# A change to a kernel

A Trainium2 kernel in Tile for eight cores. Each change is traced through the code before it is run; then its result is given, and at the end why.

## The inputs

From the reference program:

~~~python
D_MODEL = 1024
BATCH = 1
SEQ = 1024
DEPTH = 1
DN_HEAD_DIM = 128
DN_WIDTH = D_MODEL // 2
DN_HEADS = DN_WIDTH // DN_HEAD_DIM
SHORT_CONV = 4
GLA_VAL_DIM = 128
GLA_WIDTH = D_MODEL - DN_WIDTH
GLA_HEADS = GLA_WIDTH // GLA_VAL_DIM
GLA_KEY_DIM = GLA_VAL_DIM // 2
GLA_GATE_RANK = 16
GLA_TAU = 16.0
MIX_WIDTH = DN_WIDTH + GLA_WIDTH
IN_SPLITS = (DN_WIDTH, DN_WIDTH, DN_WIDTH, DN_WIDTH, DN_HEADS, DN_HEADS,
             GLA_HEADS * GLA_KEY_DIM, GLA_HEADS * GLA_KEY_DIM, GLA_WIDTH, GLA_WIDTH, GLA_GATE_RANK)
IN_WIDTH = sum(IN_SPLITS)
CHUNK = 64
D_FF = 2816
FFN_CONV = 3
ALPHA = (2.0 * DEPTH) ** 0.25
BETA_INIT = (8.0 * DEPTH) ** -0.25
EPS = 1e-6
kernel_name = "hybrid_deltanet_gla_convffn_deepnorm_adaln"
_first_inputs = setup_float32
_narrow_inputs = setup_float32
~~~

The reference program's inputs, by name, type and shape, before any split over the cores:

~~~text
x: bfloat16 [1, 1024, 1024]
c: bfloat16 [1, 1024]
ln0_g: bfloat16 [1024]
ln0_b: bfloat16 [1024]
w_ada: bfloat16 [1, 1024, 6144]
b_ada: bfloat16 [1, 6144]
w_in: bfloat16 [1, 1024, 3608]
dn_conv: bfloat16 [1, 4, 1536]
dn_a_log: bfloat16 [1, 4]
dn_dt_bias: bfloat16 [1, 4]
dn_norm_g: bfloat16 [1, 128]
gla_w_gate2: bfloat16 [1, 16, 256]
gla_b_gate: bfloat16 [1, 256]
gla_norm_g: bfloat16 [1, 128]
w_o: bfloat16 [1, 1024, 1024]
ln1_g: bfloat16 [1, 1024]
ln1_b: bfloat16 [1, 1024]
ffn_w_up: bfloat16 [1, 1024, 5632]
ffn_conv: bfloat16 [1, 3, 5632]
ffn_conv_b: bfloat16 [1, 5632]
ffn_w_down: bfloat16 [1, 2816, 1024]
ln2_g: bfloat16 [1, 1024]
ln2_b: bfloat16 [1, 1024]
~~~

## The kernel

This version passes the check below. Parts that the changes do not touch are left out, as marked.

~~~python
import numpy as np
import ml_dtypes
import concourse.bass as bass
from concourse import mybir
BF = mybir.dt.bfloat16
F32 = mybir.dt.float32
AF = mybir.ActivationFunctionType
ALU = mybir.AluOpType
AX = mybir.AxisListType
GROUPS = [list(range(8))]
ALPHA = 2.0 ** 0.25
EPS = 1e-6
NFF = 22
def input_shard_spec():
    r8 = ("core_a", "core_b", "hbm")
    hd = ("core_b", "hbm")
    return {
        "c": (None, r8),
        "w_ada": (None, r8, None),
        "dn_a_log": (None, hd),
        "gla_w_gate2": (None, None, hd),
        "gla_b_gate": (None, hd),
    }
LIMIT = 206 * 1024
LIFE = {
    "cf": (0, 1), "sumB": (4, 4), "st": (0, 0), "mv": (0, 0), "hst": (0, 0), "lnv": (0, 0), "rs": (0, 0), "th": (0, 0), "sumA": (0, 0), "t8": (0, 0), "hTh": (0, 1), "rhs2": (0, 2), "brow": (0, 1), "yd": (0, 1), "spd": (0, 1), "junk2": (4, 4), "tb": (4, 4), "sso": (4, 4), "ft": (4, 4), "ftl": (4, 4), "st2": (7, 7), "y2": (7, 7),  "id0": (0, 9), "dum": (0, 0), "acs": (0, 0), "cb": (0, 7), "wupA": (0, 6), "wupB": (1, 6), "wdn": (5, 7), "wo": (4, 5),
    "r0T": (0, 5), "zg": (3, 4), "g2b": (0, 9), "b2b": (0, 9), "gtb": (0, 9),
    "wada": (0, 3), "xs": (0, 0), "xh": (0, 0), "xn": (0, 0), "xnh": (0, 0), "xr": (0, 4), "hT": (0, 3),
    "v1": (0, 0), "v2": (0, 0), "v3": (0, 4), "wqkv": (0, 1), "wgqk": (0, 3), "wzvg": (0, 3), "wgt": (0, 0),
    "ng": (0, 3), "diag": (0, 3), "gT": (0, 1), "ya": (0, 0), "sp": (0, 1), "laU": (0, 1), "dec": (0, 1),
    "dinc": (0, 3), "dstr": (0, 2), "E1": (0, 1), "E2": (0, 3), "E3": (0, 3), "E4": (0, 3), "pre": (0, 3),
    "KT": (1, 3), "QT": (1, 3), "K": (1, 3), "Q": (1, 3), "V": (1, 3), "vg": (0, 4), "sz": (0, 1),
    "qdm": (0, 3), "qd": (0, 4), "qg": (0, 4), "kdm": (0, 3), "gkT": (0, 3), "gkd": (0, 3), "gat": (0, 4),
    "Sx": (1, 4), "gS": (1, 3), "gSb": (1, 4), "sq": (1, 2), "sqT": (1, 2), "szv": (0, 3), "ez": (3, 3), "orow": (3, 4), "dfT": (3, 4), "gSin": (2, 4), "rxg": (2, 4), "kd": (1, 3), "vk": (1, 3), "deG": (1, 3),
    "N": (2, 2), "att": (2, 4), "SP": (3, 4), "rx": (3, 4), "Sin": (4, 4), "junk": (4, 4), "oz": (4, 4),
    "send": (4, 4), "recv": (4, 4), "oT": (4, 5), "dgt": (0, 0),
    "vv": (5, 5), "ony": (5, 5), "mean": (5, 5), "msq": (5, 5), "var": (5, 5), "rstd": (5, 5), "xc": (5, 5), "xt": (5, 6),
    "h1": (5, 6), "x1T": (5, 7), "act": (6, 7), "x1": (7, 7), "y2": (7, 7), "fin": (7, 8), "allo": (8, 8),
    "X4": (2, 3), "u": (3, 4), "nw": (3, 3), "AT": (3, 3), "QeT": (3, 4), "QPT": (3, 4),
}
def _consts():
    i = np.arange(128)
    r, c = i[:, None], i[None, :]
    up = (r <= c).astype(np.float32)
    gt = (r > c).astype(np.float32)
    one = np.ones((128, 128), np.float32)
    mid = np.broadcast_to((r <= 63), (128, 128)).astype(np.float32)
    f32 = np.concatenate(
        [up, gt, one, -(up - mid) / 16.0, -up / 16.0, -gt / 16.0], axis=1
    ).astype(np.float32)
    ident = np.eye(128, dtype=np.float32)
    def bd(k):
        return ((r // k) == (c // k)).astype(np.float32)
    masks = [ident, up, (r < c).astype(np.float32), bd(8)]
    for k in (8, 16, 32, 64):
        masks.append(-(bd(2 * k) - bd(k)) * up)
    b16 = np.concatenate(masks, axis=1).astype(ml_dtypes.bfloat16)
    fl = np.zeros((8, 128, 2), np.float32)
    for p in range(8):
        fl[p, :, 0] = 1.0 if p >= 4 else 0.0
        fl[p, :, 1] = 1.0 if p > 0 else 0.0
    return f32, b16, fl
def kernel(tc, ins, outs):
    nc = tc.nc
    f32np, b16np, flnp = _consts()
    f32_d = nc.inline_tensor(f32np, name="cf32")
    b16_d = nc.inline_tensor(b16np, name="cb16")
    id_d = nc.inline_tensor(np.eye(128, dtype=np.float32).astype(ml_dtypes.bfloat16), name="cid")
    fl_d = nc.inline_tensor(flnp, name="cflag")
    pid = nc.partition_id()
    s = pid // 4
    h = pid % 4
    x = ins["x"][0]
    w_in = ins["w_in"][0].rearrange("(k p) n -> p k n", p=128)
    with tc.sbuf_pool(name="pers", bufs=1) as P, tc.psum_pool(name="ps", bufs=4) as PP:
        placed = []
        def ps(dt=F32, tag="mm"):
            return PP.tile([128, 2048 // (4 if dt == F32 else 2)], dt, name=tag, tag=tag)
        def pf(dt=F32):
            return ps(dt, "fl")
        def sb(name, shape, dt=BF, life=None):
            b, d = life or LIFE.get(name, (0, 9))
            n = 1
            for v_ in shape[1:]:
                n *= v_
            n = -(-n * (4 if dt == F32 else 2) // 32) * 32
            off = 0
            for o_, sz_, b_, d_ in sorted(placed):
                if b <= d_ and b_ <= d and off + n > o_ and o_ + sz_ > off:
                    off = o_ + sz_
            assert off + n <= LIMIT, (name, off, n, sorted(placed))
            placed.append((off, n, b, d))
            return P.tile(shape, dt, name=name, offset=off)
        cf = sb("cf", [128, 768], F32)
        cb = sb("cb", [128, 8, 128])
        ident = sb("id0", [128, 128])[:]
        flag = sb("flag", [128, 2], F32)
        U, LG, ONE = cf[:, 0:128], cf[:, 128:256], cf[:, 256:384]
        UMU = cf[:, 384:640]
        LG16 = cf[:, 640:768]
        m_inc, m_str, m_bd8 = cb[:, 1, :], cb[:, 2, :], cb[:, 3, :]
        halfm = sb("halfm", [128, 8], F32)
        halfp = sb("halfp", [128, 4], F32)
        epst = sb("epst", [128, 1], F32)
        wupA = sb("wupA", [128, 4, 5632])
        wupB = sb("wupB", [128, 4, 5632])
        wdn = sb("wdn", [128, NFF, 1024])
        wo = sb("wo", [128, 8, 1024])
        r0T = sb("r0T", [128, 8, 130])
# ... lines 110 to 115 left out
        def after(inst, others):
            inst = getattr(inst, "ins", inst)
            for o_ in others:
                tc.add_manual_dep(inst, getattr(o_, "ins", o_).name, mybir.DependencyInfo(mybir.DependencyClass.NoSync, mybir.DependencyReason.DATA), reason="table order")
        def table(name, others):
            after(nc.scalar.preload_act_table_set(name), others)
        exps, silus = [], []
        table("natural_log_exp_and_others", [])
        wada = sb("wadaA", [128, 2048], life=(0, 0))
        wadaB = sb("wada", [128, 4096])
        ccol = sb("ccol", [128, 1])
        xs = sb("xs", [128, 4, 1024])
        xh = sb("xh", [5, 1024])
        v1 = sb("v1", [64, 128])
        v1b = sb("v1b", [108, 128], life=(0, 0))
        v2 = sb("v2", [88, 128])
        v3 = sb("v3", [44, 128])
# ... lines 133 to 140 left out
        ng = sb("ng", [128, 2, 128])
        q1, q2 = nc.sync, nc.scalar
        def rows(name):
            return ins[name].rearrange("o (j p) -> (o j) p", p=128) if len(ins[name].shape) == 2 else ins[name].rearrange("(j p) -> j p", p=128)
        nc.gpsimd.memset(halfm[:], -0.5)
        nc.gpsimd.memset(halfp[:], 0.5)
        nc.gpsimd.memset(epst[:], EPS)
        dum = sb("dum", [128, 512])
        nc.vector.memset(dum[:], 0.0)
# ... lines 150 to 158 left out
        q1.dma_start(out=xh[0:3, :], in_=x[509:512, :])
        q1.dma_start(out=xh[3:5, :], in_=x[bass.ds((pid * 128 + 1022) % 1024, 2), :])
        for c in range(2):
            q1.dma_start(out=xs[:, c, :], in_=x[bass.ds(s * 512 + c * 128, 128), :])
# ... lines 163 to 168 left out
        q2.dma_start(out=ident, in_=id_d[:, :])
        def warm(n, src=None):
            pt = pf()
            for _ in range(n):
                nc.tensor.matmul(pt[:], dum[:, 0:128], dum[:] if src is None else src, start=True, stop=True)
        warm(8)
        b_adaT = cv1[:, 0:48]
        g0, b0 = cv1[:, 48:56], cv1[:, 56:64]
        g1, b1 = cv1[:, 64:72], cv1[:, 72:80]
        fcb = cv1[:, 80:124]
        with tc.manual_schedule(engines={mybir.EngineType.PE, mybir.EngineType.DVE, mybir.EngineType.Activation}):
            ce = sb("ce", [128, 4], F32)
            cond = sb("cond", [128, 1])
            nc.scalar.activation(ce[:, 0:1], ccol[:], AF.Exp, scale=-1.0)
            nc.vector.tensor_scalar(ce[:, 1:2], ce[:, 0:1], 1.0, None, op0=ALU.add)
            nc.vector.reciprocal(ce[:, 2:3], ce[:, 1:2])
# ... lines 185 to 192 left out
            lnv = sb("lnv", [128, 4], F32)
            def act_stats(src, n, mean, ssq, sm):
                nc.scalar.activation(acs[0:n, :], src, AF.Identity, accum_out=sm)
                nc.scalar.activation(mean, sm, AF.Copy, scale=-1.0 / 1024)
                nc.scalar.activation(acs[0:n, :], src, AF.Square, bias=mean, accum_out=ssq)
            act_stats(xh[:], 5, hst[:, 0:1], hst[:, 1:2], hst[:, 2:3])
            nc.scalar.activation(hst[:, 3:4], hst[:, 1:2], AF.Ln, scale=1.0 / 1024, bias=epst[0:5])
            nc.scalar.activation(hst[:, 4:5], hst[:, 3:4], AF.Exp, scale=-0.5)
            nc.gpsimd.tensor_scalar(xnh[:], xh[:], hst[:, 0:1], hst[:, 4:5], op0=ALU.add, op1=ALU.mult)
            def ada(j0, j1, name, gate, gate2=None):
                n = j1 - j0
                pt = ps()
                for j in range(j0, j1):
                    nc.tensor.matmul(pt[:, j - j0:j - j0 + 1], (wada if j < 16 else wadaB)[:, (j % 16 if j < 16 else j - 16) * 128:(j % 16 if j < 16 else j - 16) * 128 + 128], cond[:], start=True, stop=True)
                mine = sb("mine" + name, [128, n], F32, life=(0, 5))
                every = sb("every" + name, [128, 8, n], F32, life=(0, 5))
                nc.vector.tensor_copy(mine[:], pt[:, 0:n])
                if gate2 is not None:
                    nc.vector.tensor_copy(gate2, mine[:, 0:1])
                with tc.collective(replica_groups=GROUPS, shared_outs=[every[:]], sems=1) as cc:
                    cc.remote_dma_broadcast_einops(every[:], mine[:], remote_sem=cc.sems[0], repeat="R p f -> S p R f")
                    if gate is not None:
                        nc.gpsimd.tensor_copy(gate, mine[:, 0:1])
                    cc.wait_inc(cc.sems[0], 16, acquire=[every[:]])
                return every
            for c in range(2):
                for i in range(2):
                    nc.vector.bn_stats(st[:, c, i, :], xs[:, c, i * 512:(i + 1) * 512])
                nc.vector.bn_aggr(mv[:, c, :], st[:, c, :, :])
            nc.scalar.activation(lnv[:, 0:2], mv[:, 0:2, 1:2].rearrange("p a o -> p (a o)"), AF.Ln, bias=epst[:])
            nc.scalar.activation(rs[:, 0:2], lnv[:, 0:2], AF.Exp, scale=-0.5)
            warm(4, xs[:, 0, 0:512])
            warm(4, xs[:, 1, 0:512])
# ... lines 226 to 236 left out
            q1.dma_start(out=alog[:], in_=ins["dn_a_log"][:, :].to_broadcast((128, 1)))
            q1.dma_start(out=flag[:], in_=fl_d[bass.ds(pid, 1), :, :].rearrange("o p f -> (o p) f"))
            q1.dma_start(out=wqkv[:, 0], in_=w_in[:, :, bass.ds(h * 128, 128)])
            q1.dma_start(out=wqkv[:, 2], in_=w_in[:, :, bass.ds(h * 128 + 1024, 128)])
            for i, off in enumerate((1536, 3080, 2568)):
                q1.dma_start(out=wzvg[:, :, i * 128:(i + 1) * 128], in_=w_in[:, :, bass.ds(h * 128 + off, 128)])
            q1.dma_start(out=cb[:], in_=b16_d.rearrange("p (a b) -> p a b", b=128))
# ... lines 244 to 252 left out
            for c in range(2):
                nc.vector.tensor_scalar(xn[:, c, :], xs[:, c, :], mv[:, c, 0:1], rs[:, c:c + 1], op0=ALU.subtract, op1=ALU.mult)
            act_stats(xs[:, 3, :], 128, mv[:, 3, 0:1], mv[:, 3, 1:2], lnv[:, 3:4])
            nc.scalar.activation(lnv[:, 2:3], mv[:, 2, 1:2], AF.Ln, bias=epst[:])
            nc.scalar.activation(rs[:, 2:3], lnv[:, 2:3], AF.Exp, scale=-0.5)
            nc.vector.tensor_scalar(xn[:, 2, :], xs[:, 2, :], mv[:, 2, 0:1], rs[:, 2:3], op0=ALU.subtract, op1=ALU.mult)
            nc.scalar.activation(lnv[:, 3:4], mv[:, 3, 1:2], AF.Ln, scale=1.0 / 1024, bias=epst[:])
            nc.scalar.activation(rs[:, 3:4], lnv[:, 3:4], AF.Exp, scale=-0.5)
            ptk = [ps(BF) for _ in range(4)]
            pwm = pf()
            def trn(c):
                for k in range(8):
                    nc.tensor.transpose(ptk[k // 2][:, (k % 2) * 512 + c * 128:(k % 2) * 512 + (c + 1) * 128], xn[:, c, k * 128:(k + 1) * 128], ident)
# ... lines 266 to 293 left out
            hTh = sb("hTh", [128, 8, 4])
            def bc8(ap, n):
                return ap.unsqueeze(2).to_broadcast((128, 8, n))
            for k in range(8):
                if k in (0, 3, 6):
                    nc.scalar.activation(hT[:, k, :], ptk[k // 2][:, (k % 2) * 512:(k % 2) * 512 + 512], AF.Identity, bias=B1[:, k:k + 1], scale=S1[:, k:k + 1])
                else:
                    nc.vector.tensor_scalar(hT[:, k, :], ptk[k // 2][:, (k % 2) * 512:(k % 2) * 512 + 512], S1[:, k:k + 1], B1[:, k:k + 1], op0=ALU.mult, op1=ALU.add)
            xhT = sb("xhT", [128, 8, 5], F32)
# ... lines 303 to 305 left out
            nc.vector.tensor_tensor(hTh[:, :, 0:3], th[:], bc8(B1[:], 3), op=ALU.add)
        def f4(t):
            return t.rearrange("p c f -> p (c f)")
        def bc4(m, n=128):
            return m.unsqueeze(1).to_broadcast((m.shape[0], 4, n))
        gT = sb("gT", [25, 512], F32)
        rhs2 = sb("rhs2", [25, 72], F32)
# ... lines 313 to 328 left out
        pre = sb("pre", [128, 3, 516])
        def proj(i):
            pt = pf()
            for k in range(8):
                nc.tensor.matmul(pt[:], wqkv[:, i, k, :], hT[:, k, :], start=k == 0, stop=k == 7)
            if i:
                nc.vector.tensor_copy(pre[:, i, 4:516], pt[:])
            else:
                nc.scalar.copy(pre[:, i, 4:516], pt[:])
        vg = sb("vg", [128, 4, 128])
        sz = sb("szv", [128, 4, 256])
        def zvg(c):
            pt = pf()
            for k in range(8):
                nc.tensor.matmul(pt[:, 0:384], hT[:, k, c * 128:(c + 1) * 128], wzvg[:, k, :], start=k == 0, stop=k == 7)
            nc.vector.tensor_copy(vg[:, c, :], pt[:, 256:384])
            silus.append(nc.scalar.activation(sz[:, c, :], pt[:, 0:256], AF.Silu))
        KT = sb("KT", [128, 512])
        QT = sb("QT", [128, 512])
        K = sb("K", [128, 4, 128])
        Q = sb("Q", [128, 4, 128])
        V = sb("V", [128, 4, 128])
        def convT(i, dT):
            pt = pf()
            for j in range(4):
                nc.tensor.matmul(pt[:], diag[:, 3 * j + i, :], pre[:, i, 1 + j:513 + j], start=j == 0, stop=j == 3)
            silus.append(nc.scalar.activation(dT[:], pt[:], AF.Silu))
        def convR(i, dR):
            pt = pf()
            for c in range(4):
                for j in range(4):
                    nc.tensor.matmul(pt[:, c * 128:(c + 1) * 128], pre[:, i, 1 + j + 128 * c:129 + j + 128 * c], diag[:, 3 * j + i, :], start=j == 0, stop=j == 3)
            silus.append(nc.scalar.activation(f4(dR[:]), pt[:], AF.Silu))
        ssn = sb("ssn", [128, 2, 4], F32)
        rn = sb("rn", [128, 2, 4], F32)
# ... lines 364 to 368 left out
        with tc.manual_schedule(engines={mybir.EngineType.PE}):
# ... lines 370 to 380 left out
            nea = sb("nea", [128, 1], F32)
            exps.append(nc.scalar.activation(nea[:], alog[:], AF.Exp))
            nc.scalar.activation(yd[:], pyd[:, 0:32], AF.Abs)
            nc.scalar.activation(yd[:], yd[:], AF.Exp, scale=-1.0)
            nc.scalar.activation(yd[:], yd[:], AF.Ln, bias=1.0)
            nc.vector.scalar_tensor_tensor(f4(spd[:]), pyd[:, 0:32], 0.0, yd[:], op0=ALU.max, op1=ALU.add)
            la = sb("la", [128, 4], F32)
# ... lines 388 to 401 left out
            for c in range(4):
                nc.tensor.matmul(py4[:, c, :], gT[:, c * 128:(c + 1) * 128], rhs2[:, 0:64], start=True, stop=True)
            ya = sb("ya", [128, 256], F32, life=(0, 1))
            sp = sb("sp", [128, 4, 64], F32, life=(0, 1))
            nc.scalar.activation(ya[:], py[:, 0:256], AF.Abs)
            nc.scalar.activation(ya[:], ya[:], AF.Exp, scale=-1.0)
            nc.scalar.activation(ya[:], ya[:], AF.Ln, bias=1.0)
            nc.vector.scalar_tensor_tensor(f4(sp[:]), py[:, 0:256], 0.0, ya[:], op0=ALU.max, op1=ALU.add)
            proj(0)
# ... lines 411 to 420 left out
            dstr = sb("dstr", [128, 4, 128])
            exps.append(nc.scalar.activation(f4(dec[:]), pd[:], AF.Exp))
            exps.append(nc.scalar.activation(beta[:], lb[:], AF.Exp, scale=-1.0))
            exps.append(nc.scalar.activation(eG[:], pe[:, 0:12], AF.Exp))
            nc.vector.tensor_tensor(dstr[:], dec[:], bc4(m_str), op=ALU.mult)
# ... lines 426 to 448 left out
            for c in range(4):
                cc_ = slice(c * 128, (c + 1) * 128)
                nc.tensor.matmul(pkk[:, cc_], KT[:, cc_], KT[:, cc_], start=True, stop=True)
            nc.vector.tensor_scalar(ssn[:, 0, :], pss[:, 0:4], EPS, None, op0=ALU.add)
            nc.vector.reciprocal(cs[:], ssn[:, 0, :])
            nc.vector.tensor_tensor(cs[:], cs[:], beta[:], op=ALU.mult)
            N = sb("N", [128, 4, 128])
# ... lines 456 to 460 left out
        for c in range(4):
            nc.tensor.matmul(pss[:, 4 + c:5 + c], sqT[:, 1, c * 128:(c + 1) * 128], onb[:], start=True, stop=True)
        nc.vector.tensor_scalar(ssn[:, 1, :], pss[:, 4:8], EPS, None, op0=ALU.add)
        def nt(name):
            return sb(name, [128, 4, 128], life=LIFE.get(name, (2, 2)))
        ib = bc4(ident)
        ib2 = ident.unsqueeze(1).to_broadcast((128, 2, 128))
        T = {n: nt(n) for n in ("Nd", "NdT", "INdT", "N2", "A2", "N2T", "A4", "WT", "X0", "XT0", "Z0", "X1", "XT1", "X4")}
# ... lines 469 to 480 left out
        for i in range(4):
            for g in range(2):
                nc.gpsimd.tensor_tensor(Nl[i][:, 2 * g:2 * g + 2, :], N[:, 2 * g:2 * g + 2, :], cb[:, 4 + i, :].unsqueeze(1).to_broadcast((128, 2, 128)), op=ALU.mult)
            if i == 0:
                nc.gpsimd.tensor_tensor(f4(rn[:]), f4(ssn[:]), halfm[:, 0:8], op=ALU.pow)
        nc.gpsimd.tensor_tensor(ri[:], ssn[:, 0, :], rk, op=ALU.mult)
        def mm(g, lhs, rhs, eye=False):
            pt = ps()
            for i in range(2):
                c = 2 * g + i
                o_ = pt[:, i * 128:(i + 1) * 128]
                if eye:
                    nc.tensor.matmul(o_, ident, ident, start=True, stop=False)
                nc.tensor.matmul(o_, lhs[:, c, :], rhs[:, c, :], start=not eye, stop=True)
            return pt[:, 0:256].rearrange("p (c f) -> p c f", f=128)
        def inv(g):
            sl = slice(2 * g, 2 * g + 2)
            A, D = nc.scalar.copy, nc.vector.tensor_copy
            E, F = (A, D) if g == 0 else (D, A)
            nc.vector.tensor_tensor(T["Nd"][:, sl], N[:, sl], m_bd8.unsqueeze(1).to_broadcast((128, 2, 128)), op=ALU.mult)
            yield
            pt = ps(BF)
            for i in range(2):
                nc.tensor.transpose(pt[:, i * 128:(i + 1) * 128], T["Nd"][:, 2 * g + i, :], ident)
            v = pt[:, 0:256].rearrange("p (c f) -> p c f", f=128)
            A(T["NdT"][:, sl], v)
            nc.vector.tensor_tensor(T["INdT"][:, sl], ib2, v, op=ALU.subtract)
            yield
            p2 = mm(g, T["NdT"], T["Nd"])
            p2t = mm(g, T["Nd"], T["NdT"])
            A(T["N2"][:, sl], p2)
            D(T["N2T"][:, sl], p2t)
            nc.vector.tensor_tensor(T["A2"][:, sl], T["N2"][:, sl], ib2, op=ALU.add)
            yield
            p4 = mm(g, T["N2T"], T["N2"], True)
            pw = mm(g, T["A2"], T["INdT"])
            E(T["A4"][:, sl], p4)
            F(T["WT"][:, sl], pw)
            yield
            px = mm(g, T["WT"], T["A4"])
            pxt = mm(g, T["A4"], T["WT"])
            E(T["XT0"][:, sl], pxt)
            F(T["X0"][:, sl], px)
            yield
            for i in range(4):
                pz = mm(g, Nl[i], T["XT%d" % i], True)
                E(T["Z%d" % i][:, sl], pz)
                yield
                if i < 3:
                    pxt = mm(g, T["X%d" % i], T["Z%d" % i])
                    E(T["XT%d" % (i + 1)][:, sl], pxt)
                px = mm(g, T["Z%d" % i], T["X%d" % i])
                F(T["X%d" % (i + 1)][:, sl], px)
                yield
        qdm = sb("qdm", [64, 4, 128])
# ... lines 536 to 545 left out
        gSb = sb("gSb", [64, 4, 128])
        def filler():
            pq = pf()
            for k in range(8):
# ... lines 550 to 565 left out
            yield
        def run(gens):
            while gens:
                for g in list(gens):
                    try:
                        next(g)
                    except StopIteration:
                        gens.remove(g)
# ... lines 574 to 583 left out
        for c in range(4):
            zvg(c)
        table("natural_log_exp_and_others", silus)
        run([filler()])
        for c in range(4):
            if c:
                nc.gpsimd.tensor_tensor(Pg[:, c:c + 1], Pg[:, c - 1:c], E3[:, c - 1, 127:128], op=ALU.mult)
            else:
                nc.gpsimd.memset(Pg[:, 0:1], 1.0)
        nc.gpsimd.tensor_tensor(br[:], beta[:], rk, op=ALU.mult)
# ... lines 594 to 602 left out
        X = T["X4"]
# ... lines 604 to 613 left out
        AT = nt("AT")
        QeT = nt("QeT")
        pu = []
        for c in range(4):
            pt = ps()
            nc.tensor.matmul(pt[:, 0:256], X[:, c, :], vk[:, c, :], start=True, stop=True)
            nc.scalar.activation(nw[:, c, :], pt[:, 128:256], AF.Identity, scale=nbr[:, c:c + 1])
            nc.vector.tensor_scalar(u[:, c, :], pt[:, 0:128], br[:, c:c + 1], None, op0=ALU.mult)
            nc.gpsimd.tensor_scalar(deG[:, c, :], ident, eG[:, c:c + 1], None, op0=ALU.mult)
# ... lines 623 to 628 left out
        for c in range(1, 4):
            nc.vector.scalar_tensor_tensor(gS[:, c, :], gS[:, c - 1, :], E3[:, c, 127:128], pgs[0:64, c * 128:(c + 1) * 128], op0=ALU.mult, op1=ALU.add)
            if c < 3:
                nc.scalar.copy(gSb[:, c, :], gS[:, c, :])
            else:
                nc.scalar.copy(Sx[0:64, 128:256], gS[:, c, :])
        pkq = pf()
        for c in range(4):
            cc_ = slice(c * 128, (c + 1) * 128)
            nc.tensor.matmul(pkq[:, cc_], KT[:, cc_], QT[:, cc_], start=True, stop=True)
        SP = sb("SP", [128, 3, 256])
        for c in range(4):
# ... lines 641 to 644 left out
            elif c < 3:
                nc.tensor.matmul(pt[:, 0:128], AT[:, c, :], SP[:, c - 1, 0:128], start=False, stop=True)
                nc.tensor.matmul(pt[:, 128:256], AT[:, c, :], SP[:, c - 1, 128:256], start=True, stop=True)
            else:
                nc.tensor.matmul(pt[:, 0:128], AT[:, c, :], SP[:, c - 1, 0:128], start=False, stop=True)
            if c < 3:
                nc.vector.tensor_copy(SP[:, c, :], pt[:, 0:256])
            else:
                nc.vector.tensor_copy(Sx[:, 0:128], pt[:, 0:128])
            nc.scalar.activation(att[:, c, :], pkq[:, c * 128:(c + 1) * 128], AF.Identity, scale=rk[:, c:c + 1])
        rx = sb("rx", [128, 12, 256])
        nc.gpsimd.memset(rx[:, 0:4, :], 0.0)
        with tc.collective(replica_groups=GROUPS, shared_outs=[rx[:, 4:12, :]], sems=1) as cc:
            cc.remote_dma_broadcast_einops(rx[:, 4:12, :], Sx[:], remote_sem=cc.sems[0], repeat="R p f -> S p R f")
            nc.gpsimd.tensor_copy(wo[:, 0, 0:1], Sx[:, 0:1])
            cc.wait_inc(cc.sems[0], 16, acquire=[rx[:, 4:12, :]])
        q1.dma_start(out=wo[:], in_=ins["w_o"][0].rearrange("(k p) n -> p k n", p=128))
        nc.vector.tensor_tensor(att[:], att[:], dinc[:], op=ALU.mult)
        for c in range(4):
            pt = ps()
            nc.tensor.matmul(pt[:, 0:128], Q[:, c, :], deG[:, c, :], start=True, stop=False)
            nc.tensor.matmul(pt[:, 0:128], nw[:, c, :], att[:, c, :], start=False, stop=True)
            (nc.scalar.copy if c % 2 else nc.vector.tensor_copy)(QeT[:, c, :], pt[:, 0:128])
        nc.vector.tensor_tensor(gat[0:64], p4[0:64], m_inc[0:64].unsqueeze(1).to_broadcast((64, 4, 128)), op=ALU.mult)
        nc.vector.tensor_tensor(gat[64:128, :, 64:128], p4[64:128, :, 64:128], m_inc[64:128, 64:128].unsqueeze(1).to_broadcast((64, 4, 64)), op=ALU.mult)
        nc.gpsimd.tensor_tensor(zg[:].rearrange("p c a f -> p c (a f)"), sz[:], ng[:].rearrange("p a f -> p (a f)").unsqueeze(1).to_broadcast((128, 4, 256)), op=ALU.mult)
        QPT = nt("QPT")
# ... lines 672 to 675 left out
        for c in range(4):
            nc.scalar.activation(qg[:, c, :], qd[:, c, :], AF.Identity, scale=Pg[:, c:c + 1])
        sso = sb("sso", [128, 4, 2], F32)
        ft = sb("ft", [128, 4, 2], F32)
# ... lines 680 to 692 left out
        Sin = sb("Sin", [128, 256])
        nc.vector.tensor_copy(Sin[:], rx[:, bass.ds(pid, 1), :].rearrange("p o f -> p (o f)"))
        for c in range(4):
            d, g = po[c][:, 0:128], po[c][:, 128:256]
            nc.tensor.matmul(d, (QPT if c else QeT)[:, c, :], Sin[:, 0:128], start=False, stop=False)
            nc.tensor.matmul(g, qg[:, c, :], Sin[0:64, 128:256], start=False, stop=True)
            nc.vector.tensor_tensor(oz[:, c, :], po[c][:, 0:256], zg[:, c].rearrange("p a f -> p (a f)"), op=ALU.mult)
            nc.scalar.activation(junk[:, 0, :], d, AF.Square, scale=rqs[:, c:c + 1], accum_out=sso[:, c, 0:1])
            nc.scalar.activation(junk[:, 1, :], g, AF.Square, accum_out=sso[:, c, 1:2])
        nc.scalar.activation(f4(ftl[:]), f4(sso[:]), AF.Ln, scale=1.0 / 128, bias=epst[:])
        nc.scalar.activation(f4(ft[:]), f4(ftl[:]), AF.Exp, scale=-0.5)
        nc.vector.tensor_tensor(ft[:, :, 0], ft[:, :, 0], rqs[:], op=ALU.mult)
        for c in range(4):
            nc.vector.tensor_scalar(dfT[:, c, 0, :], ident, ft[:, c, 0:1], None, op0=ALU.mult)
            nc.scalar.activation(dfT[:, c, 1, :], ident, AF.Identity, scale=ft[:, c, 1:2])
        send = sb("send", [128, 8, 2, 130])
        recv = sb("recv", [128, 8, 2, 130])
        for j in range(2):
            pt = ps()
            for c in range(4):
                nc.tensor.matmul(pt[:, c * 128:(c + 1) * 128], oz[:, c, j * 128:(j + 1) * 128], dfT[:, c, j, :], start=True, stop=True)
            src = pt[:].rearrange("p (c f) -> p c f", f=128)
            A, D = (nc.scalar.copy, nc.vector.tensor_copy) if j else (nc.vector.tensor_copy, nc.scalar.copy)
            A(send[:, 0:4, j, 2:130], src)
            D(send[:, 4:8, j, 2:130], src)
        for o_ in (0, 4):
            E = nc.vector.tensor_copy if o_ else nc.scalar.copy
            E(send[:, o_ + 1:o_ + 4, :, 0:2], send[:, o_:o_ + 3, :, 128:130])
            E(send[:, o_, :, 0:2], send[:, o_ + 3, :, 128:130])
        with tc.collective(replica_groups=GROUPS, shared_outs=[recv[:]], sems=1) as cc:
            cc.remote_dma_broadcast_einops(recv[:].rearrange("p a b f -> p a (b f)"), send[:].rearrange("p a b f -> p a (b f)"), remote_sem=cc.sems[0], rearrange="R p S f -> S p R f")
            cc.wait_inc(cc.sems[0], 16, acquire=[recv[:]])
        pcv = pf(BF)
        nc.tensor.transpose(pcv[:, 0:44], v3[:], ident[0:44, 0:44])
# ... lines 727 to 745 left out
        pt = pf(BF)
        for k in range(8):
            nc.tensor.transpose(pt[:, k * 128:(k + 1) * 128], xr[:, k * 128:(k + 1) * 128], ident)
        for k in range(8):
            if k % 2:
                nc.scalar.activation(r0T[:, k, 2:130], pt[:, k * 128:(k + 1) * 128], AF.Identity, scale=g0a[:, k:k + 1], bias=b0a[:, k:k + 1])
            else:
                nc.vector.tensor_scalar(r0T[:, k, 2:130], pt[:, k * 128:(k + 1) * 128], g0a[:, k:k + 1], b0a[:, k:k + 1], op0=ALU.mult, op1=ALU.add)
        tr = sb("tr", [128, 8, 2], F32)
# ... lines 755 to 757 left out
        for j in range(2):
            E = nc.vector.tensor_copy if j else nc.scalar.copy
            E(oT[:, j, :, 2:130], recv[:, bass.ds(s * 4, 4), j, 2:130])
        nc.vector.tensor_copy(oT[:, :, :, 0:2], recv[:, bass.ds((pid + 7) % 8 // 4 * 4, 4), :, 0:2].rearrange("p h j f -> p j h f"))
        for k in range(0, NFF, 2):
            q1.dma_start(out=wdn[:, k:k + 2, :], in_=wdn_d[:, k:k + 2, :])
        vv = sb("vv", [128, 8, 2, 130])
        ony = sb("ony", [128, 128])
        nc.gpsimd.memset(ony[:], 1.0 / 1024)
        for D in range(8):
            pt = ps()
            for k in range(8):
                nc.tensor.matmul(pt[:, 0:130], wo[:, k, D * 128:(D + 1) * 128], oT[:, k // 4, k % 4, :], start=k == 0, stop=k == 7)
            nc.vector.scalar_tensor_tensor(vv[:, D, 0, :], pt[:, 0:130], gt1[:, D:D + 1], r0T[:, D, :], op0=ALU.mult, op1=ALU.add)
            nc.scalar.activation(vv[:, D, 1, :], vv[:, D, 0, :], AF.Square)
        pst = ps()
        for D in range(8):
            nc.tensor.matmul(pst[:, 0:260], ony[:], vv[:, D].rearrange("p a f -> p (a f)"), start=D == 0, stop=D == 7)
        mean = sb("mean", [128, 130], F32)
        msq = sb("msq", [128, 130], F32)
        var = sb("var", [128, 130], F32)
        rstd = sb("rstd", [128, 130])
        nc.vector.tensor_copy(mean[:], pst[:, 0:130])
        nc.scalar.activation(msq[:], pst[:, 0:130], AF.Square)
        nc.vector.scalar_tensor_tensor(var[:], pst[:, 130:260], EPS, msq[:], op0=ALU.add, op1=ALU.subtract)
        nc.scalar.activation(msq[:], var[:], AF.Ln)
        rexp = nc.scalar.activation(rstd[:], msq[:], AF.Exp, scale=-0.5)
        table("silu_and_others", [rexp])
        xc = sb("xc", [128, 8, 130])
        xt = sb("xt", [128, 8, 130])
        h1 = sb("h1", [128, 8, 130])
        for lo, hi, E in ((0, 3, nc.vector), (5, 8, nc.gpsimd), (3, 5, nc.vector)):
            E.tensor_tensor(xc[:, lo:hi], vv[:, lo:hi, 0, :], mean[:].unsqueeze(1).to_broadcast((128, hi - lo, 130)), op=ALU.subtract)
        for lo, hi, E in ((0, 2, nc.vector), (5, 8, nc.gpsimd), (2, 5, nc.vector)):
            E.tensor_tensor(xt[:, lo:hi], xc[:, lo:hi], rstd[:].unsqueeze(1).to_broadcast((128, hi - lo, 130)), op=ALU.mult)
        for k in range(8):
            if k % 2 == 0:
                nc.scalar.activation(h1[:, k, :], xt[:, k, :], AF.Identity, scale=S2[:, k:k + 1], bias=B2[:, k:k + 1])
            else:
                nc.vector.tensor_scalar(h1[:, k, :], xt[:, k, :], S2[:, k:k + 1], B2[:, k:k + 1], op0=ALU.mult, op1=ALU.add)
            nc.vector.tensor_scalar(h1[:, k, 0:2], h1[:, k, 0:2], flag[:, 1:2], None, op0=ALU.mult)
        x1T = sb("x1T", [128, 8, 128])
        for k in range(8):
            nc.gpsimd.tensor_scalar(x1T[:, k, :], xt[:, k, 2:130], g1a[:, k:k + 1], b1a[:, k:k + 1], op0=ALU.mult, op1=ALU.add)
        ring = {}
        def wk(nm):
            if nm not in ring:
                ring[nm] = [[sb("%s%d" % (nm, i_), [128, 128], life=(6, 6)) for i_ in range(4)], 0]
            lst = ring[nm]
            lst[1] += 1
            return lst[0][lst[1] % 4]
        act = sb("act", [128, NFF, 128])
        def conv(o_, j, dst):
            t0 = wk("t0")
            t1 = wk("t1")
            nc.scalar.activation(t0[:], o_[:, 2:130], AF.Identity, scale=cv3[:, j:j + 1], bias=fcb[:, j:j + 1])
            nc.vector.scalar_tensor_tensor(t1[:], o_[:, 1:129], cv2[:, 44 + j:45 + j], t0[:], op0=ALU.mult, op1=ALU.add)
            nc.vector.scalar_tensor_tensor(dst, o_[:, 0:128], cv2[:, j:j + 1], t1[:], op0=ALU.mult, op1=ALU.add)
        for i in range(NFF):
            pts = []
            for a, j in enumerate((i, NFF + i)):
                pt = pf() if a else ps()
                pts.append(pt)
                for k in range(8):
                    nc.tensor.matmul(pt[:, 0:130], (wupA if k < 4 else wupB)[:, k % 4, j * 128:(j + 1) * 128], h1[:, k, :], start=k == 0, stop=k == 7)
            gg = wk("gg")
            vl = wk("vl")
            sg = wk("sg")
            conv(pts[0][:, 0:130], i, gg[:])
            nc.scalar.activation(sg[:], gg[:], AF.Silu)
            conv(pts[1][:, 0:130], NFF + i, vl[:])
            nc.gpsimd.tensor_tensor(act[:, i, :], sg[:], vl[:], op=ALU.mult)
        x1 = sb("x1", [128, 1024])
        pt = ps(BF)
        for k in range(8):
            nc.tensor.transpose(pt[:, k * 128:(k + 1) * 128], x1T[:, k, :], ident)
        nc.scalar.copy(x1[:], pt[:])
        one32 = sb("one32", [128, 128], F32, life=(7, 7))
        nc.gpsimd.memset(one32[:], 1.0)
        gtb = sb("gtb", [128, 1024], F32, life=(7, 7))
        dgt = sb("dgt", [128, 8, 128], F32, life=(7, 7))
        for k in range(8):
            nc.vector.tensor_scalar(dgt[:, k, :], ident, gtf1[:, k:k + 1], None, op0=ALU.mult)
        g2b = sb("g2b", [128, 1024], life=(7, 9))
        b2b = sb("b2b", [128, 1024], life=(7, 9))
        q1.dma_start(out=g2b[:], in_=ins["ln2_g"][:, :].to_broadcast((128, 1024)))
        q1.dma_start(out=b2b[:], in_=ins["ln2_b"][:, :].to_broadcast((128, 1024)))
        y2 = sb("y2", [128, 1024], F32)
        yn = sb("yn", [128, 1024], life=(7, 7))
        st2 = sb("st2", [128, 4, 6], F32)
        mv2 = sb("mv2", [128, 2], F32)
        rs2 = sb("rs2", [128, 2], F32)
        fin = sb("fin", [128, 1024])
        for d in range(4):
            pt = ps()
            sl = slice(d * 256, (d + 1) * 256)
            for k in range(NFF):
                nc.tensor.matmul(pt[:, 0:256], act[:, k, :], wdn[:, k, sl], start=k == 0, stop=k == NFF - 1)
            if d == 0:
                for i in range(2):
                    pb_ = ps()
                    for k in range(4):
                        nc.tensor.matmul(pb_[:, k * 128:(k + 1) * 128], one32[:], dgt[:, 4 * i + k, :], start=True, stop=True)
                    nc.scalar.copy(gtb[:, i * 512:(i + 1) * 512], pb_[:])
            nc.vector.tensor_tensor(y2[:, sl], pt[:, 0:256], gtb[:, sl], op=ALU.mult)
            nc.vector.tensor_tensor(y2[:, sl], y2[:, sl], x1[:, sl], op=ALU.add)
            nc.vector.bn_stats(st2[:, d, :], y2[:, sl])
        nc.vector.bn_aggr(mv2[:], st2[:])
        nc.vector.tensor_scalar(rs2[:, 0:1], mv2[:, 1:2], EPS, None, op0=ALU.add)
        nc.gpsimd.tensor_tensor(rs2[:, 1:2], rs2[:, 0:1], halfm[:, 0:1], op=ALU.pow)
        allo = sb("allo", [128, 2, 8, 512])
        nmr = sb("nmr", [128, 1], F32)
        nc.vector.scalar_tensor_tensor(nmr[:], mv2[:, 0:1], -1.0, rs2[:, 1:2], op0=ALU.mult, op1=ALU.mult)
        nc.vector.tensor_scalar(yn[:, 0:512], y2[:, 0:512], mv2[:, 0:1], rs2[:, 1:2], op0=ALU.subtract, op1=ALU.mult)
        nc.scalar.activation(yn[:, 512:1024], y2[:, 512:1024], AF.Identity, scale=rs2[:, 1:2], bias=nmr[:])
        o3 = outs[0][0].rearrange("(r p) f -> p r f", p=128)
        for i in range(2):
            sl = slice(i * 512, (i + 1) * 512)
            nc.vector.tensor_tensor(yn[:, sl], yn[:, sl], g2b[:, sl], op=ALU.mult)
            nc.vector.tensor_tensor(fin[:, sl], yn[:, sl], b2b[:, sl], op=ALU.add)
        with tc.collective(replica_groups=GROUPS, shared_outs=[allo[:]], sems=2) as cc:
            for i in range(2):
                sl = slice(i * 512, (i + 1) * 512)
                cc.remote_dma_broadcast_einops(allo[:, i], fin[:, sl], remote_sem=cc.sems[i], repeat="R p f -> S p R f")
            for i in range(2):
                cc.wait_inc(cc.sems[i], 16, acquire=[allo[:, i]])
        for i in range(2):
            sl = slice(i * 512, (i + 1) * 512)
            (nc.sync if i else nc.scalar).dma_start(out=o3[:, :, sl], in_=allo[:, i])
~~~

## The check

Each version is built for the chip and then run in the instruction-level simulator with its race detector on. The run must end, and the outputs must be finite and agree with the reference within bounds. A version can fail by a data race, a semaphore race, a deadlock, NaN or inf, wrong values, a read of memory that it has not written, or a refusal by the build. The simulator fills memory that was never written with NaN and refuses most reads of bytes that still belong to an earlier tile. Tile gives a tile its slot at its first write; tiles of one tag take their slots in the order in which the code first writes them, while other ready work may be reordered; a deadlock over slots is found when the kernel is built.

## Change 1, to the kernel above

~~~diff
--- before.py
+++ after.py
@@ -2,6 +2,7 @@
 import ml_dtypes
 import concourse.bass as bass
 from concourse import mybir
+from concourse.libnrt import PhysicalAddress, get_dma_mask_from_physical, logical_to_physical_core_id
 BF = mybir.dt.bfloat16
 F32 = mybir.dt.float32
 AF = mybir.ActivationFunctionType
@@ -35,7 +36,7 @@
     "N": (2, 2), "att": (2, 4), "SP": (3, 4), "rx": (3, 4), "Sin": (4, 4), "junk": (4, 4), "oz": (4, 4),
     "send": (4, 4), "recv": (4, 4), "oT": (4, 5), "dgt": (0, 0),
     "vv": (5, 5), "ony": (5, 5), "mean": (5, 5), "msq": (5, 5), "var": (5, 5), "rstd": (5, 5), "xc": (5, 5), "xt": (5, 6),
-    "h1": (5, 6), "x1T": (5, 7), "act": (6, 7), "x1": (7, 7), "y2": (7, 7), "fin": (7, 8), "allo": (8, 8),
+    "h1": (5, 6), "x1T": (5, 7), "act": (6, 7), "x1": (7, 7), "y2": (7, 7), "fin": (7, 8), "allo": (7, 8),
     "X4": (2, 3), "u": (3, 4), "nw": (3, 3), "AT": (3, 3), "QeT": (3, 4), "QPT": (3, 4),
 }
 def _consts():
@@ -60,6 +61,11 @@
         fl[p, :, 0] = 1.0 if p >= 4 else 0.0
         fl[p, :, 1] = 1.0 if p > 0 else 0.0
     return f32, b16, fl
+def _route(arm, src, dst):
+    base = arm.logical - arm.logical % 8
+    a, b = (logical_to_physical_core_id(base + r, arm.pa.node_id) for r in (src, dst))
+    p = PhysicalAddress.from_phys(b)
+    return p.pnc, arm.pa.rid, get_dma_mask_from_physical(a, b)
 def kernel(tc, ins, outs):
     nc = tc.nc
     f32np, b16np, flnp = _consts()
@@ -807,6 +813,7 @@
             lst[1] += 1
             return lst[0][lst[1] % 4]
         act = sb("act", [128, NFF, 128])
+        fsil = []
         def conv(o_, j, dst):
             t0 = wk("t0")
             t1 = wk("t1")
@@ -824,7 +831,7 @@
             vl = wk("vl")
             sg = wk("sg")
             conv(pts[0][:, 0:130], i, gg[:])
-            nc.scalar.activation(sg[:], gg[:], AF.Silu)
+            fsil.append(nc.scalar.activation(sg[:], gg[:], AF.Silu))
             conv(pts[1][:, 0:130], NFF + i, vl[:])
             nc.gpsimd.tensor_tensor(act[:, i, :], sg[:], vl[:], op=ALU.mult)
         x1 = sb("x1", [128, 1024])
@@ -842,45 +849,54 @@
         b2b = sb("b2b", [128, 1024], life=(7, 9))
         q1.dma_start(out=g2b[:], in_=ins["ln2_g"][:, :].to_broadcast((128, 1024)))
         q1.dma_start(out=b2b[:], in_=ins["ln2_b"][:, :].to_broadcast((128, 1024)))
-        y2 = sb("y2", [128, 1024], F32)
+        table("natural_log_exp_and_others", fsil)
+        y2 = sb("y2", [128, 1024], life=(7, 7))
+        yt = sb("yt", [128, 1024], life=(7, 7))
         yn = sb("yn", [128, 1024], life=(7, 7))
-        st2 = sb("st2", [128, 4, 6], F32)
+        st2 = sb("st2", [128, 5, 6], F32)
         mv2 = sb("mv2", [128, 2], F32)
         rs2 = sb("rs2", [128, 2], F32)
         fin = sb("fin", [128, 1024])
-        for d in range(4):
+        allo = sb("allo", [128, 8, 1024])
+        edges = (0, 256, 512, 768, 896, 1024)
+        for d in range(5):
             pt = ps()
-            sl = slice(d * 256, (d + 1) * 256)
+            sl = slice(edges[d], edges[d + 1])
+            n = edges[d + 1] - edges[d]
             for k in range(NFF):
-                nc.tensor.matmul(pt[:, 0:256], act[:, k, :], wdn[:, k, sl], start=k == 0, stop=k == NFF - 1)
+                nc.tensor.matmul(pt[:, 0:n], act[:, k, :], wdn[:, k, sl], start=k == 0, stop=k == NFF - 1)
             if d == 0:
                 for i in range(2):
                     pb_ = ps()
                     for k in range(4):
                         nc.tensor.matmul(pb_[:, k * 128:(k + 1) * 128], one32[:], dgt[:, 4 * i + k, :], start=True, stop=True)
                     nc.scalar.copy(gtb[:, i * 512:(i + 1) * 512], pb_[:])
-            nc.vector.tensor_tensor(y2[:, sl], pt[:, 0:256], gtb[:, sl], op=ALU.mult)
-            nc.vector.tensor_tensor(y2[:, sl], y2[:, sl], x1[:, sl], op=ALU.add)
+            nc.vector.tensor_tensor(yt[:, sl], pt[:, 0:n], gtb[:, sl], op=ALU.mult)
+            nc.vector.tensor_tensor(y2[:, sl], yt[:, sl], x1[:, sl], op=ALU.add)
             nc.vector.bn_stats(st2[:, d, :], y2[:, sl])
         nc.vector.bn_aggr(mv2[:], st2[:])
-        nc.vector.tensor_scalar(rs2[:, 0:1], mv2[:, 1:2], EPS, None, op0=ALU.add)
-        nc.gpsimd.tensor_tensor(rs2[:, 1:2], rs2[:, 0:1], halfm[:, 0:1], op=ALU.pow)
-        allo = sb("allo", [128, 2, 8, 512])
+        nc.scalar.activation(rs2[:, 0:1], mv2[:, 1:2], AF.Ln, bias=epst[:])
+        nc.scalar.activation(rs2[:, 1:2], rs2[:, 0:1], AF.Exp, scale=-0.5)
         nmr = sb("nmr", [128, 1], F32)
         nc.vector.scalar_tensor_tensor(nmr[:], mv2[:, 0:1], -1.0, rs2[:, 1:2], op0=ALU.mult, op1=ALU.mult)
-        nc.vector.tensor_scalar(yn[:, 0:512], y2[:, 0:512], mv2[:, 0:1], rs2[:, 1:2], op0=ALU.subtract, op1=ALU.mult)
+        cuts = ((0, 256), (256, 512), (512, 1024))
         nc.scalar.activation(yn[:, 512:1024], y2[:, 512:1024], AF.Identity, scale=rs2[:, 1:2], bias=nmr[:])
-        o3 = outs[0][0].rearrange("(r p) f -> p r f", p=128)
-        for i in range(2):
-            sl = slice(i * 512, (i + 1) * 512)
+        for a, b in cuts:
+            sl = slice(a, b)
+            if b <= 512:
+                nc.vector.tensor_scalar(yn[:, sl], y2[:, sl], mv2[:, 0:1], rs2[:, 1:2], op0=ALU.subtract, op1=ALU.mult)
             nc.vector.tensor_tensor(yn[:, sl], yn[:, sl], g2b[:, sl], op=ALU.mult)
             nc.vector.tensor_tensor(fin[:, sl], yn[:, sl], b2b[:, sl], op=ALU.add)
-        with tc.collective(replica_groups=GROUPS, shared_outs=[allo[:]], sems=2) as cc:
-            for i in range(2):
-                sl = slice(i * 512, (i + 1) * 512)
-                cc.remote_dma_broadcast_einops(allo[:, i], fin[:, sl], remote_sem=cc.sems[i], repeat="R p f -> S p R f")
-            for i in range(2):
-                cc.wait_inc(cc.sems[i], 16, acquire=[allo[:, i]])
-        for i in range(2):
-            sl = slice(i * 512, (i + 1) * 512)
-            (nc.sync if i else nc.scalar).dma_start(out=o3[:, :, sl], in_=allo[:, i])
+        with tc.collective(replica_groups=GROUPS, shared_outs=[allo[:]], sems=3) as cc:
+            for arm in tc.SwitchCoreId([mybir.EngineType.Pool], n=512):
+                me = arm.logical % 8
+                pnc, rid, mask = _route(arm, me, 0)
+                for i, (a, b) in enumerate(cuts):
+                    cc.remote_dma(allo[:, me, a:b], fin[:, a:b], remote_sem=cc.sems[i], pid=pnc, routing_id=rid, dma_engine_mask=mask)
+                if me == 0:
+                    n = sum(bin(_route(arm, r, 0)[2]).count("1") for r in range(8))
+                    for i, (a, b) in enumerate(cuts):
+                        cc.wait_inc(cc.sems[i], n, acquire=[allo[:, :, a:b]])
+        o3 = outs[0][0].rearrange("(r p) f -> p r f", p=128)
+        for i, (a, b) in enumerate(cuts):
+            (nc.sync if i % 2 else nc.scalar).dma_start(out=o3[:, :, a:b], in_=allo[:, :, a:b])
~~~

### Trace

1. The hunks in order.
   - Import: three core-address helpers are added.
   - LIFE: `"allo"` goes from (8, 8) to (7, 8).
   - `_route`: from a source and a destination rank it returns a physical core, a routing id and an engine mask.
   - FFN loop: the Silu instructions are collected in `fsil`.
   - Tail, first part: a table preload is ordered after `fsil`. `y2` becomes bf16, `yt` is new, `st2` has five groups, and `allo` becomes [128, 8, 1024].
   - Down projection: the column edges are 0, 256, 512, 768, 896, 1024, with PSUM tag "mm".
   - Normalisation: Ln and Exp on ScalarE replace the add and the GpSimd pow. There are three column cuts.
   - Collective: two broadcasts become three `remote_dma` per core to rank 0, with three semaphores. The wait stands under `if me == 0`.
   - Output: three DMAs from `allo`, alternating between the scalar and sync queues.

2. Down projection. At d=0, `sl` is 0:256 and n=256. At d=2 it is 512:768 and n=256. At d=3 it is 768:896 and n=128, and at d=4 it is 896:1024 and n=128. Together these cover 1024 columns with no gap. Each group of 22 matmuls starts with `start=k == 0` in its own bank, and at most 256 fp32 columns (1024 bytes) fit in a 2 KiB bank. The tag has four slots. At d=0 two extra `pb_` tiles are taken while `pt` is still to be read. That makes three live tiles, and a fourth slot serves d=1. The `pt` reader at d=0 needs `gtb`, which comes from the two `pb_` copies, and those need no later slot. No cycle forms.

3. `yt` and `y2`. `yt[:, sl]` is written by VectorE from one PSUM input and one SBUF input (`gtb`), so only one tensor input is in PSUM. The next line reads `yt` and `x1`, both in SBUF, and writes `y2`. Each name is written before it is read. A bf16 destination in SBUF is legal for these adds, and there is no accumulator output. Does the rounding matter? `fin` was already bf16 and `x1` is bf16, so two more roundings of about 2^-9 relative size are comparable with what is already there.

4. `st2`. `bn_stats(st2[:, d, :], ...)` writes d=0..4 into a tile of five groups, and `bn_aggr` reads all five. The group sizes are now unequal: 256, 256, 256, 128, 128. Is each group weighted by its size? The six values per group leave room for counts, but the Trainium skill does not say how the aggregate weights them. This stays a small doubt and not a finding.

5. ScalarE statistics. `rs2[:, 0:1]` is Ln(var + EPS) through `bias=epst[:]`, a [128, 1] fp32 tile set early. `rs2[:, 1:2]` is Exp(-0.5 times that), which is the reciprocal root. On the variance of a finite row the Ln argument is positive. The preload names `natural_log_exp_and_others`, which the Trainium skill's ScalarE page gives as a set holding both exp and ln. `after` is given all 22 Silus of the FFN, so the preload cannot precede any of them. Later ScalarE work is copy, Ln, Exp and Identity. No Silu follows, and this closes.

6. Cuts. (0, 256) and (256, 512) get VectorE normalisation. (512, 1024) was already written by the ScalarE Identity into `yn[:, 512:1024]`. Each cut then multiplies by `g2b` and adds `b2b` into `fin`. All 1024 columns of `fin` are written before the sends.

7. Space. `allo` is 8 × 1024 × 2 = 16384 bytes, the same size as before (2 × 8 × 512 × 2), and now also lives in phase 7. `y2` shrinks from 4096 to 2048 bytes and `yt` adds 2048. Both large `wup` tiles, 45056 bytes each, end at phase 6, so 16 KiB more in phase 7 has room. The bytes that `allo` gets are in all likelihood bytes of an earlier tile of another name.

8. Sends. On rank `me`, `allo[:, me, a:b]` names a slice 256 or 512 columns wide, and `fin[:, a:b]` has the same shape. The target is `_route(arm, me, 0)`, whose destination is always rank 0. For me=0 it is the core itself; for me=3 and me=7 it is rank 0 again. On core 0, columns a:b of all eight rows are therefore written, row r by rank r. Rows are disjoint and cuts are disjoint, so no two writers share bytes.

9. Semaphores. Cut i uses `cc.sems[i]`, one semaphore per cut, with eight senders. The wait is `n = sum(bin(_route(arm, r, 0)[2]).count("1") for r in range(8))`, the sum of the engine counts in the masks. If each engine of a mask posts one increment, the sum is the full count. The Trainium skill's DMA page says that only the full count means all data landed, and the wait asks for the whole sum. The old broadcast waited for 16 from eight senders, two each, which is compatible with a two-engine mask. Different cuts cannot fill each other's count. On ranks 1 to 7 no increment of these semaphores arrives and no wait is made, so no hang arises there.

10. Readers of `allo` on core 0. The waits acquire `allo[:, :, a:b]` for the three cuts, and the output DMAs read the same three ranges. All eight rows have landed. Core 0 writes a complete output.

11. Readers of `allo` on cores 1 to 7. Who writes `allo` there? A search of the new lines gives one writer, `cc.remote_dma(allo[:, me, a:b], ...)`, and step 8 shows that it always lands in core 0. Before the change, the pattern `"R p f -> S p R f"` of the broadcast filled `allo` on every core. Core 5, for example, now receives nothing: no local copy, no memset, no remote row, not even its own row.

12. Is the output DMA limited to core 0? The lines `for i, (a, b) in enumerate(cuts):` and `(nc.sync if i % 2 else nc.scalar).dma_start(out=o3[:, :, a:b], in_=allo[:, :, a:b])` stand at function level, after the `with` block and outside `for arm in tc.SwitchCoreId(...)`. No test of `me` surrounds them. All eight cores issue all three DMAs, and seven read 16 KiB per partition that nothing wrote under that name. The bytes hold an earlier tile's contents or the NaN fill.

13. Could the collective itself count as the write? `shared_outs=[allo[:]]` declares the tile as a target of peers. It gives dependency tracking a reason to accept the reads at build, but it moves no data to cores 1 to 7. A check of owned or written bytes at run time would find the earlier tile's bytes. If such a check covered core 0 alone, and only core 0's output were compared, the version would pass. The printed code does not settle that, and the old version delivered the full result on every core.

14. Weighing. The arithmetic, PSUM use, table order and semaphore count hold as far as the printed lines show. The weight of unequal groups in `bn_aggr` is a minor doubt. The certain fact, on every schedule, is that the output DMAs on seven cores read `allo` bytes that no instruction wrote. The forecast is a refused read of unwritten or foreign bytes on a core other than 0. What remains uncertain is whether those cores' reads and outputs are examined.

Verdict before the run: it reads memory that it has not written, or goes out of bounds (chance of passing: 38 in 100).

### Result

The version read memory that it had not written, or went out of bounds.

~~~text
concourse.bass_interp.WorkerFailure: Worker process crashed during simulation: 2 (exit code 1), 3 (exit code 1), 4 (exit code 1), 6 (exit code 1), 8 (exit code 1)
Worker 2 raised RuntimeError: Attempt to read data for sbuf tensor allo_2040 (id: 210) accessed memory that's potentially conflicting with
- wupA_114 (line 99, id: 13)
(The other workers' errors are in this exception's `raised`, and on stderr.)
~~~

## Trying a fix

Steps 11 and 12 found this fault. `allo_2040` (id 210) is read by an output DMA on worker 2's core, where no row was delivered; its bytes still belong to `wupA_114` (line 99, id 13). Every core issues the output, so every core needs all eight rows.

~~~diff
--- before.py
+++ after.py
@@ -858,5 +858,7 @@
         rs2 = sb("rs2", [128, 2], F32)
         fin = sb("fin", [128, 1024])
-        allo = sb("allo", [128, 8, 1024])
+        allo = sb("allo", [128, 8192])
+        def rowsof(a, b):
+            return allo[:, 8 * a:8 * b].rearrange("p (r f) -> p r f", f=b - a)
         edges = (0, 256, 512, 768, 896, 1024)
         for d in range(5):
@@ -889,14 +891,9 @@
             nc.vector.tensor_tensor(fin[:, sl], yn[:, sl], b2b[:, sl], op=ALU.add)
         with tc.collective(replica_groups=GROUPS, shared_outs=[allo[:]], sems=3) as cc:
-            for arm in tc.SwitchCoreId([mybir.EngineType.Pool], n=512):
-                me = arm.logical % 8
-                pnc, rid, mask = _route(arm, me, 0)
-                for i, (a, b) in enumerate(cuts):
-                    cc.remote_dma(allo[:, me, a:b], fin[:, a:b], remote_sem=cc.sems[i], pid=pnc, routing_id=rid, dma_engine_mask=mask)
-                if me == 0:
-                    n = sum(bin(_route(arm, r, 0)[2]).count("1") for r in range(8))
-                    for i, (a, b) in enumerate(cuts):
-                        cc.wait_inc(cc.sems[i], n, acquire=[allo[:, :, a:b]])
+            for i, (a, b) in enumerate(cuts):
+                cc.remote_dma_broadcast_einops(rowsof(a, b), fin[:, a:b], remote_sem=cc.sems[i], repeat="R p f -> S p R f")
+            for i, (a, b) in enumerate(cuts):
+                cc.wait_inc(cc.sems[i], 16, acquire=[rowsof(a, b)])
         o3 = outs[0][0].rearrange("(r p) f -> p r f", p=128)
         for i, (a, b) in enumerate(cuts):
-            (nc.sync if i % 2 else nc.scalar).dma_start(out=o3[:, :, a:b], in_=allo[:, :, a:b])
+            (nc.sync if i % 2 else nc.scalar).dma_start(out=o3[:, :, a:b], in_=rowsof(a, b))
~~~

Each cut now reaches all eight cores, two increments per sender, 16 per semaphore, and each output DMA reads only the block that its wait acquires. The blocks span elements 0:2048, 2048:4096 and 4096:8192, still 16384 bytes in total. The three cuts and the new statistics stay. Remaining risks are the rearranged destination view, the unequal `bn_stats` groups and the bf16 rounding, none of which the first run had compared. They look small beside the fault removed. Chance of passing: 88 in 100.

The patched version passed the check.

It was not run on a chip. The patch cures the fault but gives up the send to rank 0 only, so `_route` and its import stay unused. "every core needs all eight rows" is too strong: a test of the rank around the output DMAs would also remove the reads, if the other ranks' outputs are not compared. No run shows that, and none tested the parts of the patch apart.

## Why change 1 failed

The rule that decides the case, that the simulator refuses most reads of bytes that still belong to an earlier tile, comes from the check's statement. The replaced broadcast wrote all eight rows on every core, which protected the same unguarded reads.

On a chip (not run) ranks 1 to 7 would store stale bytes, likely weights, and rank 0's rows would be unaffected. If only rank 0's output counts, the fault is the checker's objection only.

The trace in hindsight. The forecast was right. Steps 11 and 12 decided it, and step 7 had already pointed at the `wup` tiles.

Step 9 is false in "no wait is made": `cc.wait_inc` only declares a count, the join pads the other arms up to the largest, and a reader after the join waits for it. Its conclusion that no hang arises stands.

Step 9's mask count and step 13's remark on `shared_outs` were guesses, and the patched version no longer uses the mask count. The failing run closes step 13's doubt whether cores other than 0 are examined for reads; whether their outputs are compared stays open. The patched version keeps the five `bn_stats` groups and the bf16 `y2`, and passes, so the doubts of steps 3 and 4 close in the simulator.

To carry over. When a broadcast to all cores becomes a send to one core, check every later read of the received buffer that still runs on the other cores, and find what writes those bytes there.
